# A change to a kernel

A Trainium2 kernel in Tile. Each change is traced through the code before it is run; then its result is given, and at the end why.

## The reference

~~~python
import jax, jax.numpy as jnp
from jax import lax
import numpy as np
D_MODEL = 1024
BATCH = 1
SEQ = 1024
DEPTH = 1
EPS = 1e-6
MLA_HEADS = 8
MLA_NOPE = 64
MLA_ROPE = 32
MLA_VDIM = 64
MLA_Q_RANK = 384
MLA_KV_RANK = 256
MLA_QK = MLA_NOPE + MLA_ROPE
MLA_WIDTH = MLA_HEADS * MLA_VDIM
ROPE_THETA = 10000.0
Q_BLOCK = 128
GLA_HEADS = 4
GLA_DK = D_MODEL // 2
GLA_DV = D_MODEL
GLA_HK = GLA_DK // GLA_HEADS
GLA_HV = GLA_DV // GLA_HEADS
GLA_GATE_RANK = 16
GLA_GATE_NORM = 16.0
GLA_CHUNK = 64
SPLITS = (MLA_Q_RANK, MLA_KV_RANK, MLA_ROPE, MLA_WIDTH,
          GLA_DK, GLA_DK, GLA_DV, GLA_GATE_RANK, GLA_DV,
          D_MODEL, D_MODEL)
D_IN = sum(SPLITS)
kernel_name = 'hybrid_mla_gla_block'
def rmsnorm(x, g):
    xf = x.astype(jnp.float32)
    y = xf * lax.rsqrt(jnp.mean(xf * xf, axis=-1, keepdims=True) + EPS)
    return (y * g.astype(jnp.float32)).astype(x.dtype)
def rope_tables(positions):
    half = MLA_ROPE // 2
    freqs = ROPE_THETA ** (-jnp.arange(half, dtype=jnp.float32) / half)
    ang = positions.astype(jnp.float32)[..., None] * freqs
    return jnp.cos(ang)[:, :, None, :], jnp.sin(ang)[:, :, None, :]
def apply_rope(x, cos, sin):
    half = MLA_ROPE // 2
    x1 = x[..., :half].astype(jnp.float32)
    x2 = x[..., half:].astype(jnp.float32)
    return jnp.concatenate([x1 * cos - x2 * sin, x2 * cos + x1 * sin], axis=-1).astype(x.dtype)
def mla_attention(q, k, v):
    B, S, H, _ = q.shape
    nb = S // Q_BLOCK
    scale = MLA_QK ** -0.5
    qb = q.reshape(B, nb, Q_BLOCK, H, MLA_QK).transpose(1, 0, 2, 3, 4)
    kpos = jnp.arange(S)
    def block(args):
        i, qi = args
        s = jnp.einsum('bqhd,bkhd->bhqk', qi, k, preferred_element_type=jnp.float32) * scale
        qpos = i * Q_BLOCK + jnp.arange(Q_BLOCK)
        s = jnp.where(kpos[None, :] <= qpos[:, None], s, -jnp.inf)
        p = jax.nn.softmax(s, axis=-1)
        return jnp.einsum('bhqk,bkhd->bqhd', p.astype(v.dtype), v)
    o = lax.map(block, (jnp.arange(nb), qb))
    return o.transpose(1, 0, 2, 3, 4).reshape(B, S, H, MLA_VDIM)
def gla_chunked(q, k, v, log_a):
    B, S, H, DK = q.shape
    DV = v.shape[-1]
    C = GLA_CHUNK
    N = S // C
    def chunks(t):
        return t.reshape(B, N, C, H, t.shape[-1]).transpose(1, 0, 3, 2, 4).astype(jnp.float32)
    qc = chunks(q) * (DK ** -0.5)
    kc, vc, gc = chunks(k), chunks(v), chunks(log_a)
    b = jnp.cumsum(gc, axis=3)
    b_last = b[:, :, :, -1:, :]
    q_in = qc * jnp.exp(b)
    k_in = kc * jnp.exp(-b)
    k_st = kc * jnp.exp(b_last - b)
    causal = jnp.tril(jnp.ones((C, C), jnp.float32))
    attn = jnp.einsum('nbhid,nbhjd->nbhij', q_in, k_in) * causal
    o_intra = jnp.einsum('nbhij,nbhjv->nbhiv', attn, vc)
    def step(state, inp):
        q_i, k_i, v_i, dec = inp
        o = jnp.einsum('bhid,bhdv->bhiv', q_i, state)
        state = dec[:, :, 0, :, None] * state + jnp.einsum('bhjd,bhjv->bhdv', k_i, v_i)
        return state, o
    s0 = jnp.zeros((B, H, DK, DV), jnp.float32)
    _, o_inter = lax.scan(step, s0, (q_in, k_st, vc, jnp.exp(b_last)))
    o = o_intra + o_inter
    return o.transpose(1, 0, 3, 2, 4).reshape(B, S, H, DV)
def setup_inputs(seed: int = 0) -> dict:
    key = jax.random.key(seed)
    ks = jax.random.split(key, 20)
    def w(k, shape, fan_in):
        return jax.random.normal(k, shape, jnp.float32) * fan_in ** -0.5
    def gain(k, shape):
        return 1.0 + 0.02 * jax.random.normal(k, shape, jnp.float32)
    x = jax.random.normal(ks[0], (BATCH, SEQ, D_MODEL), jnp.float32)
    positions = (jnp.arange(SEQ, dtype=jnp.int32)[None, :]
                 + jax.random.randint(ks[1], (BATCH, 1), 0, 64, dtype=jnp.int32))
    return {
        'x': x,
        'positions': positions,
        'g_in': gain(ks[2], (DEPTH, D_MODEL)),
        'w_in': w(ks[3], (DEPTH, D_MODEL, D_IN), D_MODEL),
        'g_q': gain(ks[4], (DEPTH, MLA_Q_RANK)),
        'w_uq': w(ks[5], (DEPTH, MLA_Q_RANK, MLA_HEADS * MLA_QK), MLA_Q_RANK),
        'g_kv': gain(ks[6], (DEPTH, MLA_KV_RANK)),
        'w_ukv': w(ks[7], (DEPTH, MLA_KV_RANK, MLA_HEADS * (MLA_NOPE + MLA_VDIM)), MLA_KV_RANK),
        'w_gla_gate': w(ks[8], (DEPTH, GLA_GATE_RANK, GLA_DK), GLA_GATE_RANK),
        'b_gla_gate': 0.01 * jax.random.normal(ks[9], (DEPTH, GLA_DK), jnp.float32),
        'g_gla': gain(ks[10], (DEPTH, GLA_HV)),
        'w_proj_mla': w(ks[11], (DEPTH, MLA_WIDTH, D_MODEL), MLA_WIDTH),
        'w_proj_gla': w(ks[12], (DEPTH, GLA_DV, D_MODEL), GLA_DV),
        'w_out': w(ks[13], (DEPTH, D_MODEL, D_MODEL), D_MODEL),
        'g_final': gain(ks[14], (D_MODEL,)),
    }
def reference(x, positions, g_in, w_in, g_q, w_uq, g_kv, w_ukv, w_gla_gate, b_gla_gate,
              g_gla, w_proj_mla, w_proj_gla, w_out, g_final):
    B, S, _ = x.shape
    cos, sin = rope_tables(positions)
    split_points = [int(p) for p in np.cumsum(SPLITS)[:-1]]
    for l in range(DEPTH):
        h = rmsnorm(x, g_in[l])
        proj = h @ w_in[l]
        (c_q, c_kv, k_r, z_mla, q_g, k_g, v_g, a_lr, z_gla,
         gate_mla, gate_gla) = jnp.split(proj, split_points, axis=-1)
        q = (rmsnorm(c_q, g_q[l]) @ w_uq[l]).reshape(B, S, MLA_HEADS, MLA_QK)
        q = jnp.concatenate([q[..., :MLA_NOPE], apply_rope(q[..., MLA_NOPE:], cos, sin)], axis=-1)
        kv = (rmsnorm(c_kv, g_kv[l]) @ w_ukv[l]).reshape(B, S, MLA_HEADS, MLA_NOPE + MLA_VDIM)
        k_nope, v_mla = kv[..., :MLA_NOPE], kv[..., MLA_NOPE:]
        k_rope = apply_rope(k_r[:, :, None, :], cos, sin)
        k = jnp.concatenate([k_nope, jnp.broadcast_to(k_rope, (B, S, MLA_HEADS, MLA_ROPE))], axis=-1)
        o_mla = mla_attention(q, k, v_mla).reshape(B, S, MLA_WIDTH)
        y_mla = (o_mla * jax.nn.silu(z_mla)) @ w_proj_mla[l]
        log_a = jax.nn.log_sigmoid((a_lr @ w_gla_gate[l] + b_gla_gate[l]).astype(jnp.float32)) / GLA_GATE_NORM
        o_gla = gla_chunked(q_g.reshape(B, S, GLA_HEADS, GLA_HK),
                            k_g.reshape(B, S, GLA_HEADS, GLA_HK),
                            v_g.reshape(B, S, GLA_HEADS, GLA_HV),
                            log_a.reshape(B, S, GLA_HEADS, GLA_HK))
        o_gla = rmsnorm(o_gla, g_gla[l]).astype(x.dtype).reshape(B, S, GLA_DV)
        y_gla = (o_gla * jax.nn.silu(z_gla)) @ w_proj_gla[l]
        merged = jax.nn.sigmoid(gate_mla) * y_mla + jax.nn.sigmoid(gate_gla) * y_gla
        x = x + merged @ w_out[l]
    return rmsnorm(x, g_final)
_drawn_inputs = setup_inputs
def setup_inputs(seed=0):
    import zlib
    import numpy as np
    out = dict(_drawn_inputs(seed))
    spreads = {}
    factors = {'g_in': 4.277,
     'g_q': 8.0,
     'g_kv': 8.0,
     'b_gla_gate': 37.368,
     'g_gla': 30.802,
     'g_final': 8.284}
    for name, (base, spread) in spreads.items():
        noise = np.random.default_rng([zlib.crc32(name.encode()), seed]).standard_normal(out[name].shape)
        drawn = base * np.exp(spread * noise) if base else spread * noise
        out[name] = __import__('jax').numpy.asarray(drawn.astype(out[name].dtype))
    for name, factor in factors.items():
        out[name] = (out[name] * factor).astype(out[name].dtype)
    return out
~~~

## The kernel

This version passes the check below. Parts that the changes do not touch are left out, as marked.

~~~python
from contextlib import ExitStack
import concourse.bass as bass
import concourse.tile as tile
from concourse import mybir
from concourse._compat import with_exitstack
F32 = mybir.dt.float32
F32R = mybir.dt.float32r
BF16 = mybir.dt.bfloat16
I32 = mybir.dt.int32
AF = mybir.ActivationFunctionType
ALU = mybir.AluOpType
PSUM = bass.MemoryType.PSUM
DRAM = bass.MemoryType.DRAM
P = 128
D = 1024
T = 1024
TH = 512
KT = 8
EPS = 1e-6
HEADS = 8
SCALE = 96 ** -0.5
DKS = 128 ** -0.5
NEG = -1e30
V_GIN, V_GQ, V_GKV, V_GGLA, V_B, V_FREQ, V_SGN = 0, 8, 11, 13, 15, 19, 20
NVEC = 22
U_MISC, U_Q, U_K, U_ZG, U_CQ, U_CKV, U_ZM, U_GM, U_GG = 0, 1, 5, 9, 17, 20, 22, 26, 34
NUNIT = 42
INV2PI = 0.15915494309189535
MAGIC = 12582912.0
# ... lines 30 to 32 left out
PI_CLAMP = 3.1415925
HALF_PI = 1.5707963267948966
@with_exitstack
def hybrid_mla_gla_block_kernel(ctx: ExitStack, tc: tile.TileContext, x, xt, pos, vec, gfin, wf, wv, wgate,
                                wuqr, wqk, wuv, wpm, wpg, wo, idn_d, msk_d, rst_d, onh_d, spread_d, out):
    nc = tc.nc
    R = lambda ap: ap.bitcast(F32)
    def pool(name, bufs=1, space=None, stack=ctx, **kw):
        if space is not None:
            kw["space"] = space
        kw["reuse_waits"] = "tile"
        return stack.enter_context(tc.tile_pool(name=name, bufs=bufs, **kw))
    def mk(pl, shape, dt, tag, bufs=None):
        kw = {} if bufs is None else {"bufs": bufs}
        return pl.tile(shape, dt, tag=tag, name=tag, **kw)
    cst = pool("cst")
    wrp = pool("wraw", 3)
    whp = pool("whi", 3)
    wlp = pool("wlo", 2)
    xgp = pool("xg")
    up = pool("u")
    dram = pool("spill", 1, DRAM)
    pj = pool("pj", 3, PSUM)
    state = {"n": 0}
    def load_w(src, shape, lo_engine=None):
        n = shape[0] * shape[1] if len(shape) == 2 else shape[0] * shape[1] * shape[2]
        def view(t):
            f = t[:, 0:n]
            if len(shape) == 2:
                return f.rearrange("p (a b) -> p a b", a=shape[0])
            return f.rearrange("p (a b c) -> p a b c", a=shape[0], b=shape[1])
        raw = mk(wrp, [P, 1024], F32, "wraw")
        nc.sync.dma_start(out=view(raw), in_=src)
        hi = mk(whp, [P, 1024], F32R, "whi")
        nc.scalar.copy(out=hi[:, 0:n], in_=raw[:, 0:n])
        lo = mk(wlp, [P, 1024], F32R, "wlo")
        eng = lo_engine or nc.vector
        eng.tensor_tensor(out=lo[:, 0:n], in0=raw[:, 0:n], in1=R(hi[:, 0:n]), op=ALU.subtract)
        return view(hi), view(lo)
    def mm3(ps, pairs):
        n = len(pairs)
        for i, ((ah, al), (bh, bl)) in enumerate(pairs):
            nc.tensor.matmul(out=ps, lhsT=ah, rhs=bh, start=(i == 0), stop=False)
            nc.tensor.matmul(out=ps, lhsT=ah, rhs=bl, start=False, stop=False)
        for i, ((ah, al), (bh, bl)) in enumerate(pairs):
            nc.tensor.matmul(out=ps, lhsT=al, rhs=bh, start=False, stop=(i == n - 1))
    def split(hi, lo, src, lo_engine=None):
        nc.scalar.copy(out=hi, in_=src)
        (lo_engine or nc.vector).tensor_tensor(out=lo, in0=src, in1=R(hi), op=ALU.subtract)
    vecs = mk(cst, [P, NVEC], F32, "vecs")
    nc.sync.dma_start(out=vecs, in_=vec)
    def vcol(base, i=0):
        return vecs[:, base + i:base + i + 1]
    def load_xg(h):
        xh = mk(xgp, [P, KT, TH], F32R, "xh")
        xl = mk(xgp, [P, KT, TH], F32R, "xl")
# ... lines 89 to 102 left out
    idr = mk(cst, [P, P], F32R, "idr")
# ... lines 104 to 107 left out
    nc.scalar.copy(out=wgs[0:96, :], in_=gates_raw[0:96, 0:512])
# ... lines 109 to 111 left out
    msk = mk(cst, [P, 3, P], F32, "msk")
# ... lines 113 to 115 left out
    onh = mk(cst, [P, 256], F32R, "onh")
    nc.vector.tensor_copy(out=onh, in_=onh_raw[:, 0:256])
    spr_raw = mk(wrp, [P, 1024], F32, "wraw")
    nc.sync.dma_start(out=spr_raw[0:16, 0:512], in_=spread_d)
    spr = mk(cst, [16, 4, P], F32R, "spr")
    nc.vector.tensor_copy(out=spr, in_=spr_raw[0:16, 0:512].rearrange("p (a b) -> p a b", a=4))
    onec = mk(cst, [P, 1], F32, "onec")
    nc.vector.memset(onec, 1.0)
    one2 = mk(cst, [P, 2], F32, "one2")
    nc.vector.memset(one2, 1.0)
    hpi = mk(cst, [P, 1], F32, "hpi")
    nc.vector.memset(hpi, HALF_PI)
    mhalf = mk(cst, [P, 8], F32, "mhalf")
    nc.vector.memset(mhalf, -0.5)
    ggh = mk(cst, [P, 2], F32, "ggh")
    nc.vector.tensor_scalar(out=ggh, in0=vecs[:, V_GGLA:V_GGLA + 2], scalar1=0.5, scalar2=None, op0=ALU.mult)
    junk = mk(cst, [P, D], BF16, "junk")
    gst = [mk(cst, [P, 256], F32, f"gst{g}") for g in range(4)]
    ugd = dram.tile([8, P, TH], F32, tag="ugd", name="ugd")
    gtd = dram.tile([16, P, TH], F32, tag="gtd", name="gtd")
    vsp = dram.tile([P, 4, HEADS, P], F32R, tag="vsp", name="vsp")
    ksp = dram.tile([HEADS, 64, 2, TH], F32R, tag="ksp", name="ksp")
    def rsqrt_cols(dst, ssq, inv_n):
        n = ssq.shape[-1]
        ms = mk(up, [P, n], F32, f"ms{n}", bufs=2)
        nc.vector.tensor_scalar(out=ms, in0=ssq, scalar1=inv_n, scalar2=EPS, op0=ALU.mult, op1=ALU.add)
        nc.gpsimd.tensor_tensor(out=dst, in0=ms, in1=mhalf[:, 0:n], op=ALU.pow)
    def bcast_row(cols, dst):
        ps = mk(pj, [P, TH], F32, "pj")
        for t in range(4):
            nc.tensor.matmul(out=ps[:, t * P:(t + 1) * P], lhsT=cols[:, t:t + 1].broadcast_to([P, P]), rhs=idn,
                             start=True, stop=True)
        nc.scalar.copy(out=dst, in_=ps)
    for h in range(2):
        ssq = mk(up, [P, 4], F32, "ssq")
        for t in range(4):
            xr = mk(wrp, [P, 1024], F32, "wraw")
            nc.sync.dma_start(out=xr, in_=x[h, t])
            nc.scalar.activation(junk, xr, AF.Square, accum_out=ssq[:, t:t + 1])
        rcol = mk(up, [P, 4], F32, "rcol")
        rsqrt_cols(rcol, ssq, 1.0 / D)
        rbc = mk(up, [P, TH], F32, "rbc")
        bcast_row(rcol, rbc)
        xh, xl = xg.pop(h) if h in xg else load_xg(h)
        def proj(w, nk=KT):
            wh, wl = w
            ps = mk(pj, [P, TH], F32, "pj")
            mm3(ps, [((wh[:, k, :], wl[:, k, :]), (xh[:, k, :], xl[:, k, :])) for k in range(nk)])
            return ps
        def silu2(ps, dst, tmp_pool):
            zr = mk(tmp_pool, [P, TH], F32, "zr")
            nc.vector.tensor_tensor(out=zr, in0=ps, in1=rbc, op=ALU.mult)
            th = mk(tmp_pool, [P, TH], F32, "th")
            nc.scalar.activation(th, zr, AF.Tanh, scale=0.5)
            nc.vector.scalar_tensor_tensor(out=dst, in0=th, scalar=onec, in1=zr, op0=ALU.add, op1=ALU.mult)
        def gate(i, tmp_pool):
            ps = proj(load_w(wf[U_GM + i], (8, 128)))
            zr = mk(tmp_pool, [P, TH], F32, "zr")
            nc.vector.tensor_tensor(out=zr, in0=ps, in1=rbc, op=ALU.mult)
            th = mk(tmp_pool, [P, TH], F32, "th")
            nc.scalar.activation(th, zr, AF.Tanh, scale=0.5)
            nc.sync.dma_start(out=gtd[i], in_=th)
        krr = mk(up, [P, TH], F32, "krr")
        with ExitStack() as gs:
# ... lines 180 to 189 left out
            S = []
# ... lines 191 to 204 left out
            for g in range(4):
# ... lines 206 to 274 left out
                oraw = mk(gp2, [P, 4, 256], F32, "oraw")
                oss = mk(gp2, [P, 4], F32, "oss")
                for cp in range(2):
                    ups = mk(gps, [P, 2, 256], F32, "ups")
                    ops = mk(gps, [P, 2, 256], F32, "ops", bufs=2)
                    for a in range(2):
                        c = 2 * cp + a
                        cs = slice(c * P, (c + 1) * P)
                        if not (h == 1 and c == 3):
                            mm3(ups[:, a, :], [((kth[:, cs], ktl[:, cs]), (vh[:, c, :], vl[:, c, :]))])
                        prs = [((ath[:, c, :], atl[:, c, :]), (vh[:, c, :], vl[:, c, :]))]
                        if sh is not None:
                            prs.append(((qh[:, cs], ql[:, cs]), (sh, sl)))
                        mm3(ops[:, a, :], prs)
                        nc.scalar.copy(out=oraw[:, c, :], in_=ops[:, a, :])
                        nc.scalar.activation(junk[:, 0:256], oraw[:, c, :], AF.Square, accum_out=oss[:, c:c + 1])
                        if h == 1 and c == 3:
                            continue
                        sm = mk(gp2, [P, 256], F32, "sm")
                        if st is None:
                            nc.vector.tensor_copy(out=sm, in_=ups[:, a, :])
                        else:
                            nc.vector.tensor_tensor(out=sm, in0=ups[:, a, :], in1=st, op=ALU.add)
                        if c == 3:
                            nc.vector.tensor_scalar(out=gst[g], in0=sm, scalar1=dec[:, 4:5], scalar2=None, op0=ALU.mult)
                        else:
                            st = mk(gp2, [P, 256], F32, "st")
                            nc.vector.tensor_scalar(out=st, in0=sm, scalar1=dec[:, c + 1:c + 2], scalar2=None,
                                                    op0=ALU.mult)
                            sh = mk(gp2, [P, 256], F32R, "sh")
# ... lines 305 to 324 left out
        um = mk(up, [P, 4, TH], F32, "um")
        with ExitStack() as as_:
# ... lines 327 to 346 left out
            nc.scalar.activation(cn, tn, AF.Sin, scale=-1.0, bias=hpi)
            def latent(u0, n, gbase, width, tag):
                raws = mk(pp, [P, 3, TH], F32, "craw")
                sq = mk(pp, [P, TH], F32, "csq")
# ... lines 351 to 373 left out
                hi = mk(ap, [P, n, TH], F32R, "chi" + tag)
                lo = mk(ap, [P, n, TH], F32R, "clo" + tag)
                for i in range(n):
                    nc.vector.scalar_tensor_tensor(out=raws[:, i, :], in0=raws[:, i, :], scalar=vcol(gbase, i), in1=fb,
                                                   op0=ALU.mult, op1=ALU.mult)
                    split(hi[:, i, :], lo[:, i, :], raws[:, i, :], nc.gpsimd)
                return hi, lo
            kvh, kvl = latent(U_CKV, 2, V_GKV, 256, "k")
            qqh, qql = latent(U_CQ, 3, V_GQ, 384, "q")
            def rotate(raw, rows):
                sw = mk(pp, [P, TH], F32, "sw")
                nc.vector.stream_shuffle(out=sw[rows], in_=raw[rows], mask=[(i + 16) % 32 for i in range(32)])
                nc.gpsimd.tensor_tensor(out=sw[rows], in0=sw[rows], in1=sn[rows], op=ALU.mult)
                nc.vector.tensor_tensor(out=raw[rows], in0=raw[rows], in1=cn[rows], op=ALU.mult)
                nc.vector.tensor_tensor(out=raw[rows], in0=raw[rows], in1=sw[rows], op=ALU.add)
            kb = [mk(ap, [P, 2, T], F32R, f"kb{i}") for i in range(2)]
            rotate(krr, slice(96, 128))
            krs = mk(pp, [P, 2, TH], F32R, "krs")
            split(krs[96:128, 0, :], krs[96:128, 1, :], krr[96:128])
            tks = slice(h * TH, (h + 1) * TH)
            for i in range(2):
                nc.scalar.copy(out=kb[i][64:96, :, tks], in_=R(krs[96:128]))
                if h == 1:
                    nc.gpsimd.dma_start(out=kb[i][64:96, :, 0:TH], in_=krsp)
                nc.vector.tensor_copy(out=kb[i][96:98, 0, 0:nk * P], in_=onec[96:98].broadcast_to([2, nk * P]))
            if h == 0:
                krsp = dram.tile([32, 2, TH], F32R, tag="krsp", name="krsp")
                nc.gpsimd.dma_start(out=krsp, in_=krs[96:128])
            w = load_w(wuqr, (2, 3, 128))
            qr = mk(ap, [P, 2, 2, TH], F32R, "qr")
            for j in range(2):
                ps = mk(pj, [P, TH], F32, "pj")
                mm3(ps, [((w[0][:, j, k, :], w[1][:, j, k, :]), (qqh[:, k, :], qql[:, k, :])) for k in range(3)])
                qrr = mk(pp, [P, TH], F32, "qrr")
                nc.scalar.copy(out=qrr, in_=ps)
                rotate(qrr, slice(0, P))
                split(qr[:, j, 0, :], qr[:, j, 1, :], qrr)
            vm = mk(ap, [P, 4, HEADS, P], F32R, "vm")
            w = load_w(wuv, (2, 512))
            for t in range(4):
                ts_ = slice(t * P, (t + 1) * P)
                ps = mk(pj, [P, TH], F32, "pj")
                mm3(ps, [((kvh[:, k, ts_], kvl[:, k, ts_]), (w[0][:, k, :], w[1][:, k, :])) for k in range(2)])
                pv = ps.rearrange("p (a b) -> p a b", a=HEADS)
                nc.scalar.copy(out=vm[:, t, :, 0:64], in_=pv)
                nc.vector.tensor_tensor(out=vm[:, t, :, 64:128], in0=pv, in1=R(vm[:, t, :, 0:64]), op=ALU.subtract)
            if h == 0:
                nc.gpsimd.dma_start(out=vsp, in_=vm)
            ps_.close()
            lp = pool("loop", 1, stack=as_)
            ap2 = pool("att2", 2, stack=as_)
            ap3 = pool("att3", 3, stack=as_)
            rs = mk(aps_, [P, TH], F32, "rs")
            for j in range(4):
                w = load_w(wqk[j], (5, 128))
                qps = mk(pj, [P, TH], F32, "pj")
                mm3(qps, [((w[0][:, k, :], w[1][:, k, :]), (qqh[:, k, :], qql[:, k, :])) for k in range(3)])
                kps = mk(pj, [P, TH], F32, "pj")
                mm3(kps, [((w[0][:, 3 + k, :], w[1][:, 3 + k, :]), (kvh[:, k, :], kvl[:, k, :])) for k in range(2)])
                if h == 1:
                    vo = mk(ap2, [P, 4, 2, P], F32R, "vo")
                    nc.gpsimd.dma_start(out=vo, in_=vsp[:, :, 2 * j:2 * j + 2, :])
                for e in range(2):
                    hd = 2 * j + e
                    es = slice(64 * e, 64 * e + 64)
                    kk = kb[e]
                    nc.scalar.copy(out=kk[0:64, 0, tks], in_=kps[es])
                    nc.vector.tensor_tensor(out=kk[0:64, 1, tks], in0=kps[es], in1=R(kk[0:64, 0, tks]), op=ALU.subtract)
                    if h == 0:
                        nc.gpsimd.dma_start(out=ksp[hd], in_=kk[0:64, :, 0:TH])
                    else:
                        nc.gpsimd.dma_start(out=kk[0:64, :, 0:TH], in_=ksp[hd])
                    qt = mk(ap2, [P, 2, TH], F32R, "qt")
                    nc.scalar.copy(out=qt[0:64, 0, :], in_=qps[es])
                    nc.vector.tensor_tensor(out=qt[0:64, 1, :], in0=qps[es], in1=R(qt[0:64, 0, :]), op=ALU.subtract)
                    rr = slice(32 * (hd % 4), 32 * (hd % 4) + 32)
                    nc.gpsimd.tensor_copy(out=qt[64:96], in_=R(qr[rr, hd // 4]))
                    mx = mk(ap2, [P, 4, 2], F32, "mx")
                    for t in range(4):
                        parts = []
                        if h == 1:
                            parts.append((0, TH))
                        parts.append((h * TH, (t + 1) * P))
                        for b, (k0, n) in enumerate(parts):
                            ps = mk(aps_, [P, TH], F32, "sc", bufs=3)
                            nc.tensor.matmul(out=ps[:, 0:n], lhsT=qt[0:96, 0, t * P:(t + 1) * P],
                                             rhs=kk[0:96, 0, k0:k0 + n], start=True, stop=True)
                            if b == len(parts) - 1:
                                nc.vector.tensor_tensor(out=ps[:, n - P:n], in0=ps[:, n - P:n], in1=msk[:, 1, :],
                                                        op=ALU.add)
                            nc.vector.reduce_max(mx[:, t, b:b + 1], ps[:, 0:n], axis=mybir.AxisListType.X)
                    if h == 1:
                        m1 = mk(ap2, [P, 4, 1], F32, "m1")
                        nc.vector.tensor_tensor(out=m1, in0=mx[:, :, 0:1], in1=mx[:, :, 1:2], op=ALU.max)
                    else:
                        m1 = mx[:, :, 0:1]
                    mt = mk(ap2, [P, 4, 2], F32R, "mt")
                    nc.vector.tensor_scalar(out=mt[:, :, 0:1], in0=m1, scalar1=-1.0, scalar2=None, op0=ALU.mult)
                    nc.vector.scalar_tensor_tensor(out=mt[:, :, 1:2], in0=m1, scalar=-1.0, in1=R(mt[:, :, 0:1]),
                                                   op0=ALU.mult, op1=ALU.subtract)
                    ps = mk(aps_, [P, TH], F32, "sc", bufs=3)
                    for t in range(4):
                        nc.tensor.matmul(out=ps[0:2, t * P:(t + 1) * P], lhsT=mt[:, t, :], rhs=idr, start=True, stop=True)
                    nc.scalar.copy(out=qt[96:98, 0, :], in_=ps[0:2])
                    ov = mk(aps_, [P, TH], F32, "ov")
                    acc = mk(ap2, [P, TH], F32, "acc")
                    for kt in range(nk):
                        q0 = max(kt - 4 * h, 0) * P
                        n = TH - q0
                        ks = slice(kt * P, (kt + 1) * P)
                        ps = mk(aps_, [P, TH], F32, "sc", bufs=3)
                        nc.tensor.matmul(out=ps[:, 0:n], lhsT=kk[0:98, 0, ks], rhs=qt[0:98, 0, q0:TH], start=True, stop=False)
                        nc.tensor.matmul(out=ps[:, 0:n], lhsT=kk[0:96, 0, ks], rhs=qt[0:96, 1, q0:TH], start=False, stop=False)
                        nc.tensor.matmul(out=ps[:, 0:n], lhsT=kk[0:96, 1, ks], rhs=qt[0:96, 0, q0:TH], start=False, stop=True)
                        if kt >= 4 * h:
                            nc.vector.tensor_tensor(out=ps[:, 0:P], in0=ps[:, 0:P], in1=msk[:, 2, :], op=ALU.add)
                        p = acc if kt == 0 else mk(ap3, [P, TH], F32, "p")
                        nc.scalar.activation(p[:, 0:n], ps[:, 0:n], AF.Exp, scale=SCALE)
                        ph = mk(ap3, [P, TH], F32R, "ph")
                        pl = mk(ap3, [P, TH], F32R, "pl")
                        nc.scalar.copy(out=ph[:, 0:n], in_=p[:, 0:n])
                        nc.vector.tensor_tensor(out=pl[:, 0:n], in0=p[:, 0:n], in1=R(ph[:, 0:n]), op=ALU.subtract)
                        if kt > 0:
                            nc.gpsimd.tensor_tensor(out=acc[:, q0:TH], in0=acc[:, q0:TH], in1=p[:, 0:n], op=ALU.add)
                        vv = vm[:, kt - 4 * h, hd, :] if kt >= 4 * h else vo[:, kt, e, :]
                        nc.tensor.matmul(out=ov[:, q0:TH], lhsT=vv, rhs=ph[:, 0:n], start=(kt == 0), stop=False)
                        nc.tensor.matmul(out=ov[:, q0:TH], lhsT=vv, rhs=pl[:, 0:n], start=False, stop=(kt == nk - 1))
                    ah = mk(lp, [P, 2, TH], F32R, "ah")
                    split(ah[:, 0, :], ah[:, 1, :], acc)
                    oh = onh[:, 126 - 2 * hd:254 - 2 * hd]
                    nc.tensor.matmul(out=rs, lhsT=oh, rhs=ah[:, 0, :], start=(hd == 0), stop=False)
                    nc.tensor.matmul(out=rs, lhsT=oh, rhs=ah[:, 1, :], start=False, stop=(hd == 7))
                    ot = mk(lp, [64, TH], F32, "ot")
                    nc.scalar.copy(out=ot, in_=ov[64:128])
                    nc.vector.tensor_tensor(out=um[es, j, :], in0=ov[0:64], in1=ot, op=ALU.add)
                    gate(2 * hd, lp)
                    gate(2 * hd + 1, lp)
                zps = proj(load_w(wf[U_ZM + j], (8, 128)))
                sz = mk(lp, [P, TH], F32, "sz")
                silu2(zps, sz, lp)
                nc.gpsimd.tensor_tensor(out=um[:, j, :], in0=um[:, j, :], in1=sz, op=ALU.mult)
            ri = mk(lp, [64, TH], F32, "ot")[0:16]
            nc.vector.reciprocal(out=ri, in_=rs[0:16])
            rih = mk(lp, [P, 2, TH], F32R, "ah")[0:16]
            split(rih[:, 0, :], rih[:, 1, :], ri)
            for j in range(4):
                ps = mk(pj, [P, TH], F32, "pj")
                nc.tensor.matmul(out=ps, lhsT=spr[:, j, :], rhs=rih[:, 0, :], start=True, stop=False)
                nc.tensor.matmul(out=ps, lhsT=spr[:, j, :], rhs=rih[:, 1, :], start=False, stop=True)
                nc.vector.tensor_tensor(out=um[:, j, :], in0=um[:, j, :], in1=ps, op=ALU.mult)
        with ExitStack() as fs:
            fp = pool("fin", 1, stack=fs)
            fp2 = pool("fin2", 2, stack=fs)
            fps = pool("finps", 5, PSUM, stack=fs)
            gh = mk(fp, [P, 8, TH], F32R, "gh")
            gl = mk(fp, [P, 8, TH], F32R, "gl")
            mhh = mk(fp, [P, 4, TH], F32R, "mhh")
# ... lines 531 to 562 left out
            for n in range(2):
                ns = slice(n * TH, (n + 1) * TH)
                ps = [mk(fps, [P, TH], F32, "y") for _ in range(4)]
                for kp in range(4):
                    w = load_w(wo[n, kp], (2, 512))
                    for t in range(4):
                        ts_ = slice(t * P, (t + 1) * P)
                        for i in range(2):
                            k = 2 * kp + i
                            nc.tensor.matmul(out=ps[t], lhsT=zh[:, k, ts_], rhs=w[0][:, i, :], start=(k == 0), stop=False)
                            nc.tensor.matmul(out=ps[t], lhsT=zh[:, k, ts_], rhs=w[1][:, i, :], start=False, stop=False)
                            nc.tensor.matmul(out=ps[t], lhsT=zl[:, k, ts_], rhs=w[0][:, i, :], start=False, stop=(k == 7))
                for t in range(4):
                    nc.vector.scalar_tensor_tensor(out=xo[t][:, ns], in0=ps[t], scalar=0.5, in1=xo[t][:, ns],
                                                   op0=ALU.mult, op1=ALU.add)
            for t in range(4):
                fsq = mk(fp2, [P, 1], F32, "fsq")
                nc.scalar.activation(junk, xo[t], AF.Square, accum_out=fsq)
                fr = mk(fp2, [P, 1], F32, "fr")
                rsqrt_cols(fr, fsq, 1.0 / D)
                nc.vector.scalar_tensor_tensor(out=xo[t], in0=xo[t], scalar=fr, in1=gf, op0=ALU.mult, op1=ALU.mult)
                nc.sync.dma_start(out=out[h, t], in_=xo[t])
_OUTS = [((1, T, D), "float32")]
_FREQ = [1.0, 0.5623413324356079, 0.3162277638912201, 0.17782793939113617, 0.10000000149011612, 0.05623413249850273,
# ... lines 587 to 589 left out
def _layout(x, positions, g_in, w_in, g_q, w_uq, g_kv, w_ukv, w_gla_gate, b_gla_gate, g_gla, w_proj_mla, w_proj_gla,
# ... lines 591 to 596 left out
    w = w_in[0]
    def tiles(m, nk):
        return m.reshape(nk, 128, -1, 128).transpose(2, 1, 0, 3)
    misc = np.zeros((D, 128), w.dtype)
# ... lines 601 to 603 left out
    wf = np.concatenate([tiles(misc, 8), tiles(w[:, 1184:1696], 8), tiles(w[:, 1696:2208], 8), tiles(w[:, 3248:4272], 8),
                         tiles(w[:, 0:384], 8), tiles(w[:, 384:640], 8), tiles(w[:, 672:1184], 8),
                         tiles(w[:, 4272:5296], 8), tiles(w[:, 5296:6320], 8)])
# ... lines 607 to 626 left out
    vec[:, V_FREQ] = np.tile(np.array(_FREQ, f), 8)
# ... lines 628 to 630 left out
    msk = np.zeros((128, 3, 128), f)
# ... lines 632 to 636 left out
    onh = np.zeros((128, 256), f)
# ... lines 638 to 645 left out
def _build(arrays):
    import concourse.bacc as _bacc
    nc = _bacc.Bacc("TRN2", target_bir_lowering=False, num_devices=1)
    args = []
    for n, a in enumerate(arrays):
        args.append(nc.dram_tensor(f"in_{n}_dram", a.shape, mybir.dt.from_np(a.dtype), kind="ExternalInput").ap())
    o = nc.dram_tensor("out_0_dram", (1, T, D), F32, kind="ExternalOutput").ap()
    args.append(o.rearrange("o (h t p) d -> (o h) t p d", h=2, t=4))
    with tile.TileContext(nc, schedule_with_timeline_sim=True) as tc:
        hybrid_mla_gla_block_kernel(tc, *args)
    return nc
def kernel(**inputs):
    from concourse.bass_utils import run_bass_kernel_spmd as _run
    arrays = _layout(**inputs)
    nc = _build(arrays)
    r = _run(nc, [{f"in_{n}_dram": a for n, a in enumerate(arrays)}], core_ids=[0])
    return r.results[0]["out_0_dram"]
~~~

## The check

Each version is built for the chip and then run in the instruction-level simulator with its race detector on. The run must end, and the outputs must be finite and agree with the reference within bounds. A version can fail by a data race, a semaphore race, a deadlock, NaN or inf, wrong values, a read of memory that it has not written, or a refusal by the build. The simulator fills memory that was never written with NaN and refuses most reads of bytes that still belong to an earlier tile. Tile gives a tile its slot at its first write; tiles of one tag take their slots in the order in which the code first writes them, while other ready work may be reordered; a deadlock over slots is found when the kernel is built. The race detector takes semaphore waits and drains, with what follows from them, as order. Queue order serves between TensorE's matmuls and transposes, except in the row-tile case below; on another engine it does not order a compute instruction's write after an earlier compute instruction's read, whatever the distance. It also counts as data races, when nothing orders them, two engines on one PSUM bank and 32-partition quadrant, reads included; two matmuls from different row tiles of one tiling mode into one bank and quadrant; and two Pool instructions in which different Q7 cores both read or both write the same 16 partitions, the cores being counted from each operand's start partition. A wait on an engine's compute instruction covers its earlier compute instructions. Most reads of SBUF or PSUM bytes last written under another tensor's name are refused, padding included.

## Change 1, to the kernel above

~~~diff
--- before.py
+++ after.py
@@ -16,6 +16,8 @@
 T = 1024
 TH = 512
 KT = 8
+NPJ = 3
+NSC = 3
 EPS = 1e-6
 HEADS = 8
 SCALE = 96 ** -0.5
@@ -52,7 +54,7 @@
     xgp = pool("xg")
     up = pool("u")
     dram = pool("spill", 1, DRAM)
-    pj = pool("pj", 3, PSUM)
+    pj = pool("pj", NPJ, PSUM)
     state = {"n": 0}
     def load_w(src, shape, lo_engine=None):
         n = shape[0] * shape[1] if len(shape) == 2 else shape[0] * shape[1] * shape[2]
@@ -424,12 +426,14 @@
             ap2 = pool("att2", 2, stack=as_)
             ap3 = pool("att3", 3, stack=as_)
             rs = mk(aps_, [P, TH], F32, "rs")
-            for j in range(4):
+            ctxs = {}
+            def head_inputs(j):
                 w = load_w(wqk[j], (5, 128))
                 qps = mk(pj, [P, TH], F32, "pj")
                 mm3(qps, [((w[0][:, k, :], w[1][:, k, :]), (qqh[:, k, :], qql[:, k, :])) for k in range(3)])
                 kps = mk(pj, [P, TH], F32, "pj")
                 mm3(kps, [((w[0][:, 3 + k, :], w[1][:, 3 + k, :]), (kvh[:, k, :], kvl[:, k, :])) for k in range(2)])
+                vo = None
                 if h == 1:
                     vo = mk(ap2, [P, 4, 2, P], F32R, "vo")
                     nc.gpsimd.dma_start(out=vo, in_=vsp[:, :, 2 * j:2 * j + 2, :])
@@ -447,71 +451,88 @@
                     nc.scalar.copy(out=qt[0:64, 0, :], in_=qps[es])
                     nc.vector.tensor_tensor(out=qt[0:64, 1, :], in0=qps[es], in1=R(qt[0:64, 0, :]), op=ALU.subtract)
                     rr = slice(32 * (hd % 4), 32 * (hd % 4) + 32)
-                    nc.gpsimd.tensor_copy(out=qt[64:96], in_=R(qr[rr, hd // 4]))
-                    mx = mk(ap2, [P, 4, 2], F32, "mx")
-                    for t in range(4):
-                        parts = []
-                        if h == 1:
-                            parts.append((0, TH))
-                        parts.append((h * TH, (t + 1) * P))
-                        for b, (k0, n) in enumerate(parts):
-                            ps = mk(aps_, [P, TH], F32, "sc", bufs=3)
-                            nc.tensor.matmul(out=ps[:, 0:n], lhsT=qt[0:96, 0, t * P:(t + 1) * P],
-                                             rhs=kk[0:96, 0, k0:k0 + n], start=True, stop=True)
-                            if b == len(parts) - 1:
-                                nc.vector.tensor_tensor(out=ps[:, n - P:n], in0=ps[:, n - P:n], in1=msk[:, 1, :],
-                                                        op=ALU.add)
-                            nc.vector.reduce_max(mx[:, t, b:b + 1], ps[:, 0:n], axis=mybir.AxisListType.X)
+                    nc.scalar.copy(out=qt[64:96], in_=R(qr[rr, hd // 4]))
+                    ctxs[hd] = (kk, qt, vo)
+            def row_max(hd):
+                kk, qt, vo = ctxs[hd]
+                mx = mk(ap2, [P, 4, 2], F32, "mx")
+                for t in range(4):
+                    parts = []
                     if h == 1:
-                        m1 = mk(ap2, [P, 4, 1], F32, "m1")
-                        nc.vector.tensor_tensor(out=m1, in0=mx[:, :, 0:1], in1=mx[:, :, 1:2], op=ALU.max)
-                    else:
-                        m1 = mx[:, :, 0:1]
-                    mt = mk(ap2, [P, 4, 2], F32R, "mt")
-                    nc.vector.tensor_scalar(out=mt[:, :, 0:1], in0=m1, scalar1=-1.0, scalar2=None, op0=ALU.mult)
-                    nc.vector.scalar_tensor_tensor(out=mt[:, :, 1:2], in0=m1, scalar=-1.0, in1=R(mt[:, :, 0:1]),
-                                                   op0=ALU.mult, op1=ALU.subtract)
-                    ps = mk(aps_, [P, TH], F32, "sc", bufs=3)
-                    for t in range(4):
-                        nc.tensor.matmul(out=ps[0:2, t * P:(t + 1) * P], lhsT=mt[:, t, :], rhs=idr, start=True, stop=True)
-                    nc.scalar.copy(out=qt[96:98, 0, :], in_=ps[0:2])
-                    ov = mk(aps_, [P, TH], F32, "ov")
-                    acc = mk(ap2, [P, TH], F32, "acc")
-                    for kt in range(nk):
-                        q0 = max(kt - 4 * h, 0) * P
-                        n = TH - q0
-                        ks = slice(kt * P, (kt + 1) * P)
-                        ps = mk(aps_, [P, TH], F32, "sc", bufs=3)
-                        nc.tensor.matmul(out=ps[:, 0:n], lhsT=kk[0:98, 0, ks], rhs=qt[0:98, 0, q0:TH], start=True, stop=False)
-                        nc.tensor.matmul(out=ps[:, 0:n], lhsT=kk[0:96, 0, ks], rhs=qt[0:96, 1, q0:TH], start=False, stop=False)
-                        nc.tensor.matmul(out=ps[:, 0:n], lhsT=kk[0:96, 1, ks], rhs=qt[0:96, 0, q0:TH], start=False, stop=True)
-                        if kt >= 4 * h:
-                            nc.vector.tensor_tensor(out=ps[:, 0:P], in0=ps[:, 0:P], in1=msk[:, 2, :], op=ALU.add)
-                        p = acc if kt == 0 else mk(ap3, [P, TH], F32, "p")
-                        nc.scalar.activation(p[:, 0:n], ps[:, 0:n], AF.Exp, scale=SCALE)
-                        ph = mk(ap3, [P, TH], F32R, "ph")
-                        pl = mk(ap3, [P, TH], F32R, "pl")
-                        nc.scalar.copy(out=ph[:, 0:n], in_=p[:, 0:n])
-                        nc.vector.tensor_tensor(out=pl[:, 0:n], in0=p[:, 0:n], in1=R(ph[:, 0:n]), op=ALU.subtract)
-                        if kt > 0:
-                            nc.gpsimd.tensor_tensor(out=acc[:, q0:TH], in0=acc[:, q0:TH], in1=p[:, 0:n], op=ALU.add)
-                        vv = vm[:, kt - 4 * h, hd, :] if kt >= 4 * h else vo[:, kt, e, :]
-                        nc.tensor.matmul(out=ov[:, q0:TH], lhsT=vv, rhs=ph[:, 0:n], start=(kt == 0), stop=False)
-                        nc.tensor.matmul(out=ov[:, q0:TH], lhsT=vv, rhs=pl[:, 0:n], start=False, stop=(kt == nk - 1))
-                    ah = mk(lp, [P, 2, TH], F32R, "ah")
-                    split(ah[:, 0, :], ah[:, 1, :], acc)
-                    oh = onh[:, 126 - 2 * hd:254 - 2 * hd]
-                    nc.tensor.matmul(out=rs, lhsT=oh, rhs=ah[:, 0, :], start=(hd == 0), stop=False)
-                    nc.tensor.matmul(out=rs, lhsT=oh, rhs=ah[:, 1, :], start=False, stop=(hd == 7))
-                    ot = mk(lp, [64, TH], F32, "ot")
-                    nc.scalar.copy(out=ot, in_=ov[64:128])
-                    nc.vector.tensor_tensor(out=um[es, j, :], in0=ov[0:64], in1=ot, op=ALU.add)
-                    gate(2 * hd, lp)
-                    gate(2 * hd + 1, lp)
-                zps = proj(load_w(wf[U_ZM + j], (8, 128)))
-                sz = mk(lp, [P, TH], F32, "sz")
-                silu2(zps, sz, lp)
-                nc.gpsimd.tensor_tensor(out=um[:, j, :], in0=um[:, j, :], in1=sz, op=ALU.mult)
+                        parts.append((0, TH))
+                    parts.append((h * TH, (t + 1) * P))
+                    for b, (k0, n) in enumerate(parts):
+                        ps = mk(aps_, [P, TH], F32, "sc", bufs=NSC)
+                        nc.tensor.matmul(out=ps[:, 0:n], lhsT=qt[0:96, 0, t * P:(t + 1) * P],
+                                         rhs=kk[0:96, 0, k0:k0 + n], start=True, stop=True)
+                        if b == len(parts) - 1:
+                            nc.vector.tensor_tensor(out=ps[:, n - P:n], in0=ps[:, n - P:n], in1=msk[:, 1, :],
+                                                    op=ALU.add)
+                        nc.vector.reduce_max(mx[:, t, b:b + 1], ps[:, 0:n], axis=mybir.AxisListType.X)
+                if h == 1:
+                    m1 = mk(ap2, [P, 4, 1], F32, "m1")
+                    nc.vector.tensor_tensor(out=m1, in0=mx[:, :, 0:1], in1=mx[:, :, 1:2], op=ALU.max)
+                else:
+                    m1 = mx[:, :, 0:1]
+                mt = mk(ap2, [P, 4, 2], F32R, "mt")
+                nc.vector.tensor_scalar(out=mt[:, :, 0:1], in0=m1, scalar1=-1.0, scalar2=None, op0=ALU.mult)
+                nc.vector.scalar_tensor_tensor(out=mt[:, :, 1:2], in0=m1, scalar=-1.0, in1=R(mt[:, :, 0:1]),
+                                               op0=ALU.mult, op1=ALU.subtract)
+                ps = mk(aps_, [P, TH], F32, "sc", bufs=NSC)
+                for t in range(4):
+                    nc.tensor.matmul(out=ps[0:2, t * P:(t + 1) * P], lhsT=mt[:, t, :], rhs=idr, start=True, stop=True)
+                nc.scalar.copy(out=qt[96:98, 0, :], in_=ps[0:2])
+            def weighted(hd):
+                kk, qt, vo = ctxs[hd]
+                j, e = hd // 2, hd % 2
+                es = slice(64 * e, 64 * e + 64)
+                ov = mk(aps_, [P, TH], F32, "ov")
+                acc = mk(ap2, [P, TH], F32, "acc")
+                for kt in range(nk):
+                    q0 = max(kt - 4 * h, 0) * P
+                    n = TH - q0
+                    ks = slice(kt * P, (kt + 1) * P)
+                    ps = mk(aps_, [P, TH], F32, "sc", bufs=NSC)
+                    nc.tensor.matmul(out=ps[:, 0:n], lhsT=kk[0:98, 0, ks], rhs=qt[0:98, 0, q0:TH], start=True, stop=False)
+                    nc.tensor.matmul(out=ps[:, 0:n], lhsT=kk[0:96, 0, ks], rhs=qt[0:96, 1, q0:TH], start=False, stop=False)
+                    nc.tensor.matmul(out=ps[:, 0:n], lhsT=kk[0:96, 1, ks], rhs=qt[0:96, 0, q0:TH], start=False, stop=True)
+                    if kt >= 4 * h:
+                        nc.vector.tensor_tensor(out=ps[:, 0:P], in0=ps[:, 0:P], in1=msk[:, 2, :], op=ALU.add)
+                    p = acc if kt == 0 else mk(ap3, [P, TH], F32, "p")
+                    nc.scalar.activation(p[:, 0:n], ps[:, 0:n], AF.Exp, scale=SCALE)
+                    ph = mk(ap3, [P, TH], F32R, "ph")
+                    pl = mk(ap3, [P, TH], F32R, "pl")
+                    nc.scalar.copy(out=ph[:, 0:n], in_=p[:, 0:n])
+                    nc.vector.tensor_tensor(out=pl[:, 0:n], in0=p[:, 0:n], in1=R(ph[:, 0:n]), op=ALU.subtract)
+                    if kt > 0:
+                        nc.gpsimd.tensor_tensor(out=acc[:, q0:TH], in0=acc[:, q0:TH], in1=p[:, 0:n], op=ALU.add)
+                    vv = vm[:, kt - 4 * h, hd, :] if kt >= 4 * h else vo[:, kt, e, :]
+                    nc.tensor.matmul(out=ov[:, q0:TH], lhsT=vv, rhs=ph[:, 0:n], start=(kt == 0), stop=False)
+                    nc.tensor.matmul(out=ov[:, q0:TH], lhsT=vv, rhs=pl[:, 0:n], start=False, stop=(kt == nk - 1))
+                ah = mk(lp, [P, 2, TH], F32R, "ah")
+                split(ah[:, 0, :], ah[:, 1, :], acc)
+                oh = onh[:, 126 - 2 * hd:254 - 2 * hd]
+                nc.tensor.matmul(out=rs, lhsT=oh, rhs=ah[:, 0, :], start=(hd == 0), stop=False)
+                nc.tensor.matmul(out=rs, lhsT=oh, rhs=ah[:, 1, :], start=False, stop=(hd == 7))
+                ot = mk(lp, [64, TH], F32, "ot")
+                nc.scalar.copy(out=ot, in_=ov[64:128])
+                nc.vector.tensor_tensor(out=um[es, j, :], in0=ov[0:64], in1=ot, op=ALU.add)
+            head_inputs(0)
+            row_max(0)
+            for hd in range(HEADS):
+                if hd + 1 < HEADS:
+                    if hd % 2 == 1:
+                        head_inputs(hd // 2 + 1)
+                    row_max(hd + 1)
+                weighted(hd)
+                gate(2 * hd, lp)
+                gate(2 * hd + 1, lp)
+                if hd % 2 == 1:
+                    j = hd // 2
+                    zps = proj(load_w(wf[U_ZM + j], (8, 128)))
+                    sz = mk(lp, [P, TH], F32, "sz")
+                    silu2(zps, sz, lp)
+                    nc.gpsimd.tensor_tensor(out=um[:, j, :], in0=um[:, j, :], in1=sz, op=ALU.mult)
             ri = mk(lp, [64, TH], F32, "ot")[0:16]
             nc.vector.reciprocal(out=ri, in_=rs[0:16])
             rih = mk(lp, [P, 2, TH], F32R, "ah")[0:16]
~~~

### Trace

1. Inventory, in diff order.
   - Hunks 1 and 2: constants `NPJ = 3` and `NSC = 3` replace literals. Pool "pj" stays at 3 and tag "sc" at 3.
   - Hunk 3: the `j` loop becomes `head_inputs(j)`. It touches `wqk[j]`, `qps` and `kps` (pj), `vo` (ap2), `vsp`. `vo = None` is added.
   - Hunk 4a: inside it, both `e` heads write `kb[e]` rows 0:64, `ksp`, and `qt` (ap2, 2 slots). The `qt[64:96]` copy moves from Pool to ScalarE. `ctxs[hd] = (kk, qt, vo)`.
   - Hunk 4b: `row_max(hd)`: `mx`, `m1`, `mt`, "sc", and `qt[96:98, 0]`.
   - Hunk 4c: `weighted(hd)`: `ov`, `acc`, "sc", `p`, `ph`, `pl`, `ah`, `rs`, `ot`, `um`.
   - Hunk 4d: the driver calls `row_max(hd + 1)`, and for odd `hd` also `head_inputs(hd // 2 + 1)`, before `weighted(hd)`.

2. Constants and PSUM. One [P, 512] fp32 tile is one 2 KiB bank. pj takes 3, sc 3, and `rs` and `ov` one each where `aps_` keeps its default: 8 of 8, as before the change. The pool line for `aps_` is left out, but no PSUM tag or count changes. No new bank is asked for.

3. The moved copy: `nc.scalar.copy(out=qt[64:96], in_=R(qr[rr, hd // 4]))`. Source and destination are [32, 2, 512], starting at partition 32*(hd % 4) and at 64. ScalarE reads and writes SBUF, and `qr` was written in full by `split` for both `j` before the loop. The F32R output from an F32 view matches the other ScalarE splits. Operand legality closes.

4. Slots of `qt`. Does issuing two heads early form a cycle? First writes run qt0, qt1, qt2, qt3.
   - At hd=1, `head_inputs(1)` writes qt2 into qt0's slot. The readers of qt0, `row_max(0)` and `weighted(0)`, are already earlier in the code.
   - qt3 needs qt1's slot, and qt1 is still read by `weighted(1)`, which comes later in the code. So qt3's first write waits for `weighted(1)`.
   - Does `weighted(1)` need qt3? It reads `kb[1]`, qt1, `vm` and vo0, and allocates ov, acc, sc, p, ph, pl. `row_max(2)`, whose sc tiles come first, needs qt2, `kb[0]`, mx, mt and sc, with m1 for h=1, besides the constants msk and idr. None of these waits on qt3.
   - Tile may run other ready work past the blocked ScalarE copy. `qps` holds one pj slot meanwhile, and `weighted` takes no pj slot.
   - hd=3 and hd=5 repeat the pattern with qt5 against qt3 and qt7 against qt5. No closed cycle appears.

5. Slots of the other ap2 tags. `vo`: vo1 is written while vo0 is live, and there are 2 slots. vo2, at hd=3, takes vo0's slot, last read by `weighted(1)`, which is earlier in code. `mx` and `mt` are consumed within `row_max`. `acc` and `ah` live within one `weighted`. These close.

6. The tiles not rotated by a tag: `kb = [mk(ap, [P, 2, T], F32R, f"kb{i}") for i in range(2)]`. There are two tiles in all for each `h`, and `kk = kb[e]`. Is the K data of an odd head still there when `weighted` reads it? By hand for h=0, where `tks` is 0:512:
   - `head_inputs(0)`: kb[0][0:64] holds K of head 0, kb[1][0:64] holds K of head 1.
   - `row_max(0)`; then hd=0: `row_max(1)` reads kb[1] with head 1's keys, which is right. `weighted(0)` reads kb[0] with head 0's keys, also right.
   - hd=1: `head_inputs(1)` comes first. For e=0 it writes `kk[0:64, 0, tks]` and `kk[0:64, 1, tks]` of kb[0] with head 2. For e=1 it writes kb[1] with head 3. `row_max(2)` follows.
   - `weighted(1)` then takes `ctxs[1]`, whose `kk` is the same object kb[1], and runs `lhsT=kk[0:98, 0, ks]`. The last writer in code order is head 3.

7. Can scheduling rescue it? Dependencies follow code order: the write of kb[1] for head 3 waits for `row_max(1)`'s reads, and `weighted(1)`'s reads wait for that write. Every legal schedule gives `weighted(1)` head 3's nope keys. With h=1, the DMA `kk[0:64, :, 0:TH]` from `ksp[hd]` overwrites the old half in the same way. The accesses are ordered, so there is no race, and the bytes keep kb1's name, so no stale-tile read is refused.

8. Which heads are hit: hd=1 reads head 3's keys, hd=3 reads head 5's, hd=5 reads head 7's. At hd=7 no further `head_inputs` runs, so it is right. Even heads: kb[0] is rewritten at hd=1, after `weighted(0)`, and `weighted(2)` runs at hd=2, before hd=3. These are right.

9. Finite or not? `qt[96:98]` carries the negated row maximum of head 1 against its own keys, while the scores use head 3's keys, so the exponent is no longer bounded by about zero.
   - Scale: `g_q` and `g_kv` are about 8, and the projections have unit-variance weights, so the elements of q and k_nope are about 8 each. The nope sum over 64 terms has a deviation near 8*64 = 512, times `SCALE` 0.102, about 52.
   - The shared rope part cancels for row 0, which has one key. Its exponent is the difference of two independent values, deviation about 74.
   - fp32 exp overflows above about 88.7. At about -88 to -103 and below it goes to zero or subnormal. Row 0 therefore leaves the range on one side or the other with a chance near 0.2 for each of three heads. Rows 1 to about 30 add many further chances, since maxima over few keys still differ by 35 to 60.

10. What follows from either side. Overflow: p is inf, ph inf, and pl = inf - inf is NaN. `acc` is inf, and its split is NaN too. The `rs` matmul with `onh` carries inf times zero across rows. Underflow of a whole row: `acc` is 0, `rs` 0, `reciprocal` gives inf, and `rih` lo becomes NaN. Then `spr` spreads NaN over the query column, `um` takes it, and it reaches `out`.

11. Remaining places. `rs` accumulates from hd=0 to hd=7 in order, with start at 0 and stop at 7. `um[es, j]` is written for both e before `silu2`. The gates cover 0..15 once each. These close.

12. Weighing. The certain fault is the overwrite of kb[1] by `head_inputs(hd // 2 + 1)` ahead of `weighted(hd)` for hd 1, 3 and 5. It makes the values wrong on every schedule. The mismatched row maximum very likely drives exp out of range in some early row, so NaN or inf is expected before a finite mismatch could be judged. A finite wrong result is the second possibility, and a slot deadlock over qt3 a distant third.

Verdict before the run: it produces NaN or inf (chance of passing: 2 in 100).

### Result

The version produced NaN or inf.

~~~text
NonfiniteError: dt.float32@sc_2565_set:[[512, 128], [1, 512]]_acted has 3 nonfinite elements, 0.00457763671875%
~~~

## Trying a fix

Steps 6 to 9 found it. The message names an `sc` tile after activation: 3 nonfinite elements, 0.00457763671875% of 128 by 512, so Exp overflowed. A repair must write odd heads' `kb[1]` after `weighted(hd)`; splitting `head_inputs` needs no further SBUF, unlike more `kb` tiles.

~~~diff
--- before.py
+++ after.py
@@ -438,6 +438,7 @@
                     vo = mk(ap2, [P, 4, 2, P], F32R, "vo")
                     nc.gpsimd.dma_start(out=vo, in_=vsp[:, :, 2 * j:2 * j + 2, :])
-                for e in range(2):
-                    hd = 2 * j + e
+                return qps, kps, vo
+            def head_keys(hd, qps, kps, vo):
+                    e = hd % 2
                     es = slice(64 * e, 64 * e + 64)
                     kk = kb[e]
@@ -518,12 +519,17 @@
                 nc.scalar.copy(out=ot, in_=ov[64:128])
                 nc.vector.tensor_tensor(out=um[es, j, :], in0=ov[0:64], in1=ot, op=ALU.add)
-            head_inputs(0)
+            pair = head_inputs(0)
+            head_keys(0, *pair)
+            head_keys(1, *pair)
             row_max(0)
             for hd in range(HEADS):
                 if hd + 1 < HEADS:
                     if hd % 2 == 1:
-                        head_inputs(hd // 2 + 1)
+                        pair = head_inputs(hd // 2 + 1)
+                        head_keys(hd + 1, *pair)
                     row_max(hd + 1)
                 weighted(hd)
+                if hd % 2 == 1 and hd + 1 < HEADS:
+                    head_keys(hd + 2, *pair)
                 gate(2 * hd, lp)
                 gate(2 * hd + 1, lp)
~~~

Each `kb[e]` is now rewritten only after the last `weighted` that reads it, and `row_max(hd + 1)` still precedes `weighted(hd)`. The new `qt` write likewise follows its slot's last reader. `qps` and `kps` stay live through `weighted(hd)`, which takes no `pj` slot, and are read before the gates, so no slot cycle shows. No tile is added. A second fault hidden behind the overflow remains possible but unlikely. Chance of passing: 88 in 100.

The patched version passed the check.

The run confirms that rewriting `kb[1]` after `weighted(hd)` clears the overflow; the patched version was not run on a chip. The patch cures the fault. It gives up writing `kb[1]` for heads 3, 5 and 7 ahead of `weighted(hd)` for hd 1, 3 and 5; their projections into `qps` and `kps` still come ahead of it. "must write odd heads' `kb[1]` after `weighted(hd)`" is too strong: a separate key tile would also do, given space. No other place with the slip shows.

## Why change 1 failed

Rule: outside run-time loops and branches, and where Tile orders the accesses, a read of a tile allocated once gets, byte for byte, the latest write before that read in code order. Tile keeps the overwrite before the later read, so this is no race but a certain wrong operand; that follows from the code. The row maximum bounds `AF.Exp` only for the keys it was taken over. The original loop was protected because each head finished before the next write of its `kb[e]`.

By the code, a chip would also compute with the wrong keys: real harm.

The trace in hindsight. The verdict was right. Steps 6 and 7 decided it, and step 8's list of heads holds on recount. Step 9 predicted the overflow at the exponential; its 52 and 74 recompute, but "unit-variance weights" is false: `fan_in ** -0.5` gives variance 1/fan_in, and it is the projected sum that has unit variance apart from the gain, which multiplies the input of the projection. The estimate is unaffected. Step 10's path onward to `out` was not seen, since the simulator stopped at the activation. The doubt over a `qt` slot deadlock is settled: the failing version was built and reached that activation. Step 2's PSUM total rested on a left-out pool line.

To carry over. When a loop is split so that the next iteration's inputs are written before the current one is consumed, list the tiles allocated once outside it, and check that none has bytes rewritten ahead, in code order, of the last reader of their earlier contents. A softmax maximum is sure to bound the exponent only if every key of the weighted pass was among the keys that the maximum was taken over, with the same contents.
